# A change to a kernel

A Trainium2 kernel in raw Bass. Each change is traced through the code before it is run; then its result is given, and at the end why.

## The inputs

From the reference program:

~~~python
D_MODEL = 1024
BATCH = 1
SEQ = 2048
DEPTH = 2
N_META = 16
BLOCK = 128
ROPE_THETA = 10000.0
NORM_EPS = 1e-6
NEG_INF = -1e30
A_HEADS = 16
A_KV_HEADS = 2
A_HEAD_DIM = D_MODEL // A_HEADS
A_GROUP = A_HEADS // A_KV_HEADS
A_WINDOW = 128
A_Q_W = A_HEADS * A_HEAD_DIM
A_KV_W = A_KV_HEADS * A_HEAD_DIM
A_QKV = A_Q_W + 2 * A_KV_W
B_HEADS = 16
B_NOPE = 64
B_ROPE = 32
B_V = 64
B_Q_RANK = D_MODEL // 4
B_KV_RANK = D_MODEL // 8
B_IN = B_Q_RANK + B_KV_RANK + B_ROPE
N_GROUPS = 4
EXPERTS_PER_GROUP = 8
N_EXPERTS = N_GROUPS * EXPERTS_PER_GROUP
TOP_K = 2
D_EXPERT = D_MODEL // 4
MOE_BLOCK = 128
N_A_LAYERS = (DEPTH + 1) // 2
N_B_LAYERS = DEPTH // 2
kernel_name = "hybrid_swa_sink_mla_hier_moe_meta"
_drawn_inputs = setup_inputs
def setup_inputs(seed: int = 0) -> dict:
    key = jax.random.key(seed)
    ks = iter(jax.random.split(key, 32))
    f32 = jnp.float32
    def nrm(shape):
        return jax.random.normal(next(ks), shape, f32)
    def dense(shape, fan_in):
        return nrm(shape) * (fan_in ** -0.5)
    def gain(shape):
        return 1.0 + 0.02 * nrm(shape)
    return {
        "x": nrm((BATCH, SEQ, D_MODEL)),
        "meta_tokens": nrm((N_META, D_MODEL)),
        "attn_norm": gain((DEPTH, D_MODEL)),
        "ffn_norm": gain((DEPTH, D_MODEL)),
        "final_norm": gain((D_MODEL,)),
        "a_w_qkv": dense((N_A_LAYERS, D_MODEL, A_QKV), D_MODEL),
        "a_b_qkv": 0.02 * nrm((N_A_LAYERS, A_QKV)),
        "a_sinks": 0.5 * nrm((N_A_LAYERS, A_HEADS)),
        "a_w_o": dense((N_A_LAYERS, A_Q_W, D_MODEL), A_Q_W),
        "a_b_o": 0.02 * nrm((N_A_LAYERS, D_MODEL)),
        "b_w_in": dense((N_B_LAYERS, D_MODEL, B_IN), D_MODEL),
        "b_q_norm": gain((N_B_LAYERS, B_Q_RANK)),
        "b_kv_norm": gain((N_B_LAYERS, B_KV_RANK)),
        "b_w_uq": dense((N_B_LAYERS, B_Q_RANK, B_HEADS * (B_NOPE + B_ROPE)), B_Q_RANK),
        "b_w_ukv": dense((N_B_LAYERS, B_KV_RANK, B_HEADS * (B_NOPE + B_V)), B_KV_RANK),
        "b_w_o": dense((N_B_LAYERS, B_HEADS * B_V, D_MODEL), B_HEADS * B_V),
        "moe_w_group": dense((DEPTH, D_MODEL, N_GROUPS), D_MODEL),
        "moe_b_group": 0.01 * nrm((DEPTH, N_GROUPS)),
        "moe_w_router": dense((DEPTH, D_MODEL, N_EXPERTS), D_MODEL),
        "moe_b_router": 0.01 * nrm((DEPTH, N_EXPERTS)),
        "moe_w_gate": dense((DEPTH, N_EXPERTS, D_MODEL, D_EXPERT), D_MODEL),
        "moe_w_up": dense((DEPTH, N_EXPERTS, D_MODEL, D_EXPERT), D_MODEL),
        "moe_w_down": dense((DEPTH, N_EXPERTS, D_EXPERT, D_MODEL), D_EXPERT),
    }
def setup_inputs(seed=0):
    import zlib
    import numpy as np
    out = dict(_drawn_inputs(seed))
    spreads = {}
    factors = {'final_norm': 2.877,
     'a_sinks': 6.854,
     'b_q_norm': 5.696,
     'b_kv_norm': 6.176,
     'moe_b_group': 3.599}
    for name, (base, spread) in spreads.items():
        noise = np.random.default_rng([zlib.crc32(name.encode()), seed]).standard_normal(out[name].shape)
        drawn = base * np.exp(spread * noise) if base else spread * noise
        out[name] = __import__('jax').numpy.asarray(drawn.astype(out[name].dtype))
    for name, factor in factors.items():
        out[name] = (out[name] * factor).astype(out[name].dtype)
    return out
~~~

## The kernel

This version passes the check below. Parts that the changes do not touch are left out, as marked.

~~~python
import math
from contextlib import ExitStack
import concourse.bass as bass
import numpy as np
from concourse import mybir
F32 = mybir.dt.float32
F32R = mybir.dt.float32r
BF16 = mybir.dt.bfloat16
I32 = mybir.dt.int32
U32 = mybir.dt.uint32
ALU = mybir.AluOpType
ACT = mybir.ActivationFunctionType
AX = mybir.AxisListType
P = 128
D = 1024
DC = D // P
SEQ = 2048
META = 16
NT = 1 + SEQ // P
ROWS = NT * P
EPS = 1e-6
MASKED = -1e30
HEADS, HD = 16, 64
QW, KVW = HEADS * HD, 2 * HD
# ... lines 25 to 27 left out
QR, KVR, ROPE = D // 4, D // 8, 32
B_IN = QR + KVR + ROPE
QD = HD + ROPE
B_SCALE = QD ** -0.5
# ... lines 32 to 43 left out
class At:
# ... lines 45 to 51 left out
    def live(self, total=NT):
# ... lines 53 to 69 left out
def over_steps(eng, first, last, loop_from, loop_to, body, unroll=2):
# ... lines 71 to 78 left out
class Space:
# ... lines 80 to 85 left out
    def sb(self, name, shape, dt=F32):
        return self.ctx.enter_context(self.nc.sbuf_tensor(f"{self.tag}_{name}", shape, dt))
    def ps(self, name, shape, dt=F32):
        return self.ctx.enter_context(self.nc.psum_tensor(f"{self.tag}_{name}", shape, dt))
    def sem(self, name):
        self.taken.append(self.nc.alloc_semaphore(f"{self.tag}_{name}"))
        return self.taken[-1]
    def sems(self, name, k):
        return [self.sem(f"{name}{i}") for i in range(k)]
# ... lines 95 to 98 left out
def tile_at(i):
    return slice(i.c, i.c + 1) if i.turn is None else bass.ds(i.n, 1)
def bcast(vec, n):
    return vec.rearrange("(a n) -> a n", a=1).to_broadcast([P, n])
def attention_a(nc, io, dram):
    with ExitStack() as ctx:
        s = Space(nc, ctx, "aa")
        PAIRS = HEADS // 2
        NP = NT * PAIRS
# ... lines 108 to 112 left out
        ident = s.sb("ident", [P, P])
# ... lines 114 to 127 left out
        q_hi, q_lo = s.sb("q_hi", [P, 2, DC, P], F32R), s.sb("q_lo", [P, 2, DC, P], F32R)
        k_hi, k_lo = s.sb("k_hi", [P, 4, BAND], F32R), s.sb("k_lo", [P, 4, BAND], F32R)
        v = s.sb("v", [P, NT, KVW])
# ... lines 131 to 152 left out
        w_in = s.sems("w_in", NS)
        w_high, w_split = s.sem("w_high"), s.sem("w_split")
        x_in = s.sems("x_in", 2)
        cs_in = s.sems("cs_in", 2)
# ... lines 157 to 180 left out
        o_out = s.sems("o_out", 2)
        NCONST = 3
        def live(n):
            return 0 <= n < NT
# ... lines 185 to 188 left out
        with nc.Block() as block:
            @block.sync
            def _(sp):
                sp.dma_start(ident[:, :], io["ident"]).then_inc(early, 16)
# ... lines 193 to 222 left out
                for k in range(4):
                    for g in range(2):
                        at = META * (2 * k + g)
                        sp.dma_start(vmeta[at:at + META, k, HD * g:HD * g + HD], v[0:META, 0, HD * g:HD * g + HD]).then_inc(vm_ready, 16)
                for p in range(0, NT + 1):
# ... lines 228 to 233 left out
                for b in range(2):
                    sp.wait_ge(o_out[b], 16 * ((NT + 1 - b) // 2))
            @block.gpsimd
            def _(pool):
# ... lines 238 to 252 left out
                def rope(n, lo, heads):
                    hi = lo + heads * HD
                    cos = cs[:, n % 2, 0:HD].unsqueeze(1).to_broadcast([P, heads, HD])
                    nsin = cs[:, n % 2, HD:HD + HD // 2].unsqueeze(1).to_broadcast([P, heads, HD // 2])
                    sin = cs[:, n % 2, HD + HD // 2:2 * HD].unsqueeze(1).to_broadcast([P, heads, HD // 2])
# ... lines 258 to 264 left out
                def scale(H):
# ... lines 266 to 269 left out
                    for c in range(2):
                        band = heads[:, 4 * c:4 * c + 4, META:BAND]
                        nc.gpsimd.tensor_tensor(band, band, by[:, 4 * c:4 * c + 4].unsqueeze(2).to_broadcast([P, 4, 2 * P]), ALU.mult).then_inc(scaled, 1)
                    nc.gpsimd.tensor_tensor(pmeta[:, H % 2, :].rearrange("p (h k) -> p h k", k=META), heads[:, :, 0:META],
                                            by.unsqueeze(2).to_broadcast([P, 8, META]), ALU.mult).then_inc(scaled, 1)
                    pool.drain()
                for n in range(NT):
# ... lines 277 to 296 left out
                for H in range(2 * NT - 5, NH):
                    scale(H)
            @block.scalar
            def _(act):
# ... lines 301 to 313 left out
                def raise_q(n, b):
# ... lines 315 to 317 left out
                    nc.scalar.copy(q_hi[:, n % 2, 4 * b:4 * b + 4, :].rearrange("p c t -> p (c t)"), PRJ[:, :]).then_inc(qk_high, 1)
# ... lines 319 to 377 left out
            def _(dve):
# ... lines 379 to 382 left out
                def add(n, g):
# ... lines 384 to 387 left out
                    to, r = slice(512 * g, 512 * g + min(GW[g], QW + KVW - 512 * g)), rstd[:, n % 2:n % 2 + 1]
# ... lines 389 to 394 left out
                def lower_q(n, b):
                    dve.wait_ge(qk_high, 3 * n + 1 + b)
                    nc.vector.tensor_tensor(q_lo[:, n % 2, 4 * b:4 * b + 4, :].rearrange("p c t -> p (c t)"), PRJ[:, :],
                                            q_hi[:, n % 2, 4 * b:4 * b + 4, :].rearrange("p c t -> p (c t)").bitcast(F32), ALU.subtract).then_inc(qk_low, 1)
# ... lines 399 to 482 left out
            def _(pe):
                pe.wait_ge(early, 32)
                def flip_x(n, b):
# ... lines 486 to 493 left out
                    for c in range(4):
                        last = nc.tensor.transpose(PRJ[:, P * c:P * c + P], x[:, n % 2, 512 * b + P * c:512 * b + P * c + P], ident[:, :])
                    last.then_inc(flipped_x, 1)
                def project(n, g):
# ... lines 498 to 503 left out
                    to, w = PRJ[:, 0:GW[g]], slice(512 * g, 512 * g + GW[g])
# ... lines 505 to 511 left out
                def flip_q(n, b):
# ... lines 513 to 517 left out
                    for c in range(4):
                        last = nc.tensor.transpose(PRJ[:, P * c:P * c + P], qr[:, 512 * b + P * c:512 * b + P * c + P], ident[:, :])
                    last.then_inc(flipped_qk, 1)
                def flip_k(n):
                    pe.wait_ge(roped, 2 * n + 2)
                    pe.wait_ge(qk_low, 3 * n + 2)
                    nc.tensor.transpose(PRJ[:, 0:P], qr[:, QW:], ident[:, :]).then_inc(flipped_qk, 1)
# ... lines 525 to 536 left out
                for q in range(NP + 7):
                    n, k = divmod(q, PAIRS)
                    if q < NP:
# ... lines 540 to 545 left out
                        for c, (qs, ks) in enumerate(((q_hi, k_hi), (q_hi, k_lo), (q_lo, k_hi))):
# ... lines 547 to 552 left out
                    if 0 <= u < NP:
# ... lines 554 to 559 left out
                        for a in range(4):
                            g, b = divmod(a, 2)
                            last = nc.tensor.transpose(PT[:, i % 2, P * a:P * a + P], prob[:, H % 3, i, g, META + P * b:META + P * b + P], ident[:, :])
                        last.then_inc(flipped, 1)
                        if i == 3:
                            pe.wait_ge(scaled, 3 * H + 3)
                            pe.wait_ge(copied_dve, 3 * H + 2)
                            nc.tensor.transpose(PT[:, 0, 0:P], pmeta[:, H % 2, :], ident[:, :]).then_inc(flipped, 1)
# ... lines 568 to 592 left out
def project_and_route(nc, io, dram, keep, layer):
    with ExitStack() as ctx:
# ... lines 595 to 598 left out
        T = NT - skip
# ... lines 600 to 608 left out
        ident = s.sb("ident", [P, P])
# ... lines 610 to 617 left out
        info = s.sb("info", [P, NT, 7])
# ... lines 619 to 657 left out
        w_in = s.sems("w_in", 4)
# ... lines 659 to 663 left out
        o_in = s.sems("o_in", 2)
        res_in = s.sems("res_in", 2)
# ... lines 666 to 684 left out
        scattered = s.sems("scattered", 2)
        h_out = s.sems("h_out", 2)
        xn_out = s.sems("xn_out", 2)
        with nc.Block() as block:
            @block.sync
            def _(sp):
                def weights(c):
                    if c >= 4:
                        sp.wait_ge(w_split, c - 3)
                    if first:
                        for g in range(2):
                            at = QW // 2 * g + HD * c
                            sp.dma_start(wo[HD * g:HD * g + HD, c % 4, :], io["a_w_o"][0, at:at + HD, :]).then_inc(w_in[c % 4], 16)
# ... lines 698 to 729 left out
                def step(i):
                    if i.turn is None and i.c == 0:
# ... lines 732 to 738 left out
                        sp.dma_start(ident[:, :], io["ident"]).then_inc(early, 16)
# ... lines 740 to 834 left out
            def _(dve):
# ... lines 836 to 847 left out
                def route(j):
# ... lines 849 to 867 left out
                    nc.vector.tensor_tensor(picked[:, :, :], lg[:, 8:8 + EXPERTS].rearrange("p (g e) -> p g e", e=PER),
                                            ghot[:, :].unsqueeze(2).to_broadcast([P, GROUPS, PER]), ALU.mult)
                    dve.drain()
                    nc.vector.reduce_sum(el[:, :], picked[:, :, :].rearrange("p g e -> p e g"), AX.X)
# ... lines 872 to 882 left out
                    about = info[:, skip:NT, :][:, tile_at(j), :].rearrange("p a k -> p (a k)")
# ... lines 884 to 894 left out
                    nc.vector.tensor_scalar(keep["weights"][:, skip:NT, :][:, tile_at(j), :].rearrange("p a k -> p (a k)"), eexp[:, :], esum[:, :], None, ALU.mult)
                    dve.drain().then_inc(weighed, 1)
                def place_tile(j):
# ... lines 898 to 900 left out
                    about = info[:, skip:NT, :][:, tile_at(j), :].rearrange("p a k -> p (a k)")
# ... lines 902 to 943 left out
                nc.vector.reduce_sum(cnt[:, EXPERTS:EXPERTS + 1], junk[:, :], AX.X)
# ... lines 945 to 948 left out
            def _(pe):
# ... lines 950 to 956 left out
                def products(i, b, c):
                    w = slice(512 * b, 512 * b + 512)
# ... lines 959 to 978 left out
                def step(i):
# ... lines 980 to 982 left out
                    if j.live(T):
                        pe.wait_ge(xn_ready, j.count(1, 1))
                        for b in range(2):
                            if j.after(1):
                                pe.wait_ge(copied_x, j.back(1).count(2, 1 + b))
                            for c in range(4 * b, 4 * b + 4):
                                last = nc.tensor.transpose(TX[:, b, P * (c % 4):P * (c % 4) + P], xn[:, j.slot, P * c:P * c + P], ident[:, :])
# ... lines 990 to 1004 left out
def experts(nc, io, dram, keep, layer):
    with ExitStack() as ctx:
# ... lines 1007 to 1010 left out
        ident = s.sb("ident", [P, P])
# ... lines 1012 to 1041 left out
        slot_in = s.sems("slot_in", 4)
        sources = s.sem("sources")
        listed = s.sem("listed")
        gu_in = s.sems("gu_in", 4)
        d_in = s.sems("d_in", 4)
        x_in, xr_in = s.sems("x_in", 4), s.sems("xr_in", 4)
# ... lines 1048 to 1057 left out
        y_out = s.sems("y_out", 2)
# ... lines 1059 to 1065 left out
        with nc.Block() as block:
            @block.sync
            def _(sp):
                def slots_of(e):
# ... lines 1070 to 1072 left out
                    rest = pick(slots[:, P:CAP, :], e).unsqueeze(0).to_broadcast([QN, REST, 2])
                    sp.dma_start(slot[:, e.slot4, 1, :], rest).then_inc(slot_in[e.slot4], 16)
                def step(e):
                    if e.c == 0 and e.turn is None:
                        slots_of(e)
                        sp.dma_start(quarter[:, :], io["quarter"]).then_inc(early, 16)
                        sp.dma_start(ident[:, :], io["ident"]).then_inc(consts, 16)
# ... lines 1080 to 1090 left out
                    if layer == 1 and (e.c in (2, 3, 4, 5) if e.turn is None else e.c == 6):
                        t = (e.c + 4) if e.turn is None else e.turn
                        at = slice(t, t + 1) if e.turn is None else bass.ds(t, 1)
                        sp.dma_start(keep["h"][:, at, :].rearrange("p a d -> p (a d)"),
                                     dram["h"][P:ROWS, :].rearrange("(t p) d -> t p d", p=P)[at, :, :].rearrange("a p d -> (a p) d")
# ... lines 1096 to 1162 left out
            def _(dve):
# ... lines 1164 to 1180 left out
                def along(t, of, width):
                    return t.unsqueeze(2).to_broadcast([1, of, width])
                def across(t, of, width):
                    return t.unsqueeze(1).to_broadcast([1, of, width])
                def list_beyond(k):
# ... lines 1186 to 1191 left out
                    if k == 2:
                        nc.vector.reduce_sum(blocks[:, :], grid[:, :, 0:OVER], AX.X)
# ... lines 1194 to 1197 left out
                    if k == 5:
                        nc.vector.reduce_sum(upto[:, :], grid[:, :, :], AX.X)
# ... lines 1200 to 1202 left out
                    if k == 7:
                        nc.vector.reduce_sum(whose[:, :], grid[:, :, :], AX.X)
                    if k == 8:
                        nc.vector.tensor_tensor(grid[:, :, :], grid[:, :, :], across(blocks[:, :], BEYOND, EXPERTS), ALU.mult)
                    if k == 9:
                        nc.vector.reduce_sum(ahead[:, :], grid[:, :, :], AX.X)
# ... lines 1209 to 1253 left out
            def _(pe):
                pe.wait_ge(consts, 32)
                def step(e):
                    if e.live(EXPERTS):
                        pe.wait_ge(x_in[e.slot4], (e.uses4 + 1) * 16)
                        for b in range(2):
# ... lines 1260 to 1263 left out
                            for c in range(4 * b, 4 * b + 4):
                                last = nc.tensor.transpose(T[:, (b + e.c) % 2, P * (c % 4):P * (c % 4) + P], x[:, e.slot4, P * c:P * c + P], ident[:, :])
# ... lines 1266 to 1268 left out
                        for k in range(DC // QN):
                            last = nc.tensor.transpose(T[:, e.c % 2, P * k:P * k + P], xr[:, e.slot4, P * k:P * k + P], ident[:, :])
# ... lines 1271 to 1285 left out
                    if g.live(EXPERTS):
                        pe.wait_ge(d_split, g.count(1, 1))
                        pe.wait_ge(h_ready, g.count(1, 1))
                        for b in range(2):
                            if g.after(1):
                                pe.wait_ge(y_act if b else y_dve, g.count(2 if b else 1, 0))
                            for k in range(FC):
                                hi, lo = h_hi[:, g.slot, k, :], h_lo[:, g.slot, k, :]
                                w = slice(512 * b, 512 * b + 512)
# ... lines 1295 to 1306 left out
def combine_and_project_b(nc, io, dram, keep):
    with ExitStack() as ctx:
        s = Space(nc, ctx, "pb")
        win = s.sb("win", [P, DC, B_IN])
        wuq = s.sb("wuq", [P, QR // P, HEADS * QD])
# ... lines 1312 to 1314 left out
        wuq_hi, wuq_lo = s.sb("wuq_hi", [P, QR // P, HEADS * QD], F32R), s.sb("wuq_lo", [P, QR // P, HEADS * QD], F32R)
# ... lines 1316 to 1319 left out
        ident = s.sb("ident", [P, P])
# ... lines 1321 to 1338 left out
        q = s.sb("q", [P, 2, HEADS * QD])
        qrot = s.sb("qrot", [P, HEADS, ROPE])
        qT = s.sb("qT", [QD, 2, HEADS, P])
# ... lines 1342 to 1345 left out
        win_in = s.sems("win_in", 2)
        held = s.sem("held")
        passed = s.sem("passed")
        h_in, y_in, cs_in = s.sems("h_in", 2), s.sems("y_in", 2), s.sems("cs_in", 4)
# ... lines 1350 to 1372 left out
        h_out, k_out, v_out, q_out = (s.sems(n, 2) for n in ("h_out", "k_out", "v_out", "q_out"))
        def columns(i):
            if i.turn is None:
                return slice(0, META) if i.c == 0 else slice(META + (i.c - 1) * P, META + i.c * P)
            return bass.ds(i.n * P - (P - META), P)
        with nc.Block() as block:
            @block.sync
            def _(sp):
# ... lines 1381 to 1392 left out
                sp.dma_start(ident[:, :], io["ident"]).then_inc(ident_in, 16)
# ... lines 1394 to 1402 left out
                def step(i):
# ... lines 1404 to 1407 left out
                    if j.live():
# ... lines 1409 to 1427 left out
                        for to, at, end in pieces:
                            sp.dma_start(to, values[at:end]).then_inc(v_out[j.slot], 16)
# ... lines 1430 to 1438 left out
                over_steps(sp, 0, 3 + NT, 4, NT - 5, step, unroll=4)
                for b in range(2):
                    n = (NT + 1 - b) // 2
# ... lines 1442 to 1446 left out
            def _(pool):
                nc.gpsimd.memset(half[:, :], -0.5)
                pool.drain()
                def rope(x, rot, out, i, n):
                    t = cs[:, i.slot4, :]
                    e = ROPE // 2
                    cos, nsin, sin = (t[:, a:b].unsqueeze(1).to_broadcast([P, n, b - a]) for a, b in
# ... lines 1454 to 1460 left out
                def step(i):
                    k = i.back(2)
                    if k.live():
                        pool.wait_ge(q_act, k.count(2, 2))
                        pool.wait_ge(q_dve, k.count(1, 1))
                        x = q[:, k.slot, :].rearrange("p (h d) -> p h d", d=QD)[:, :, HD:QD]
# ... lines 1467 to 1489 left out
                over_steps(pool, -1, 2 + NT, 4, NT - 1, step, unroll=4)
            @block.scalar
            def _(act):
# ... lines 1493 to 1502 left out
                def step(i):
# ... lines 1504 to 1540 left out
                    if k.live():
                        for a in (0, 2):
# ... lines 1543 to 1545 left out
                            nc.scalar.copy(qT[:, k.slot, 4 * a:4 * a + 4, :].rearrange("p c t -> p (c t)"), B[0:QD, 4 + a, :]).then_inc(qT_act, 1)
# ... lines 1547 to 1550 left out
                over_steps(act, -1, 2 + NT, 4, NT - 1, step, unroll=4)
            @block.vector
            def _(dve):
# ... lines 1554 to 1582 left out
                def step(i):
# ... lines 1584 to 1613 left out
                    if k.live():
                        for a in (1, 3):
# ... lines 1616 to 1618 left out
                            nc.vector.tensor_copy(qT[:, k.slot, 4 * a:4 * a + 4, :].rearrange("p c t -> p (c t)"), B[0:QD, 4 + a, :]).then_inc(qT_dve, 1)
# ... lines 1620 to 1633 left out
                over_steps(dve, -1, 2 + NT, 4, NT - 1, step, unroll=4)
            @block.tensor
            def _(pe):
# ... lines 1637 to 1641 left out
                def step(i):
                    j, k = i.back(1), i.back(2)
                    if i.live():
                        pe.wait_ge(xn_ready, i.count(1, 1))
                        for b in range(2):
                            if i.after(2):
                                pe.wait_ge(q_dve if b else q_act, k.count(1 if b else 2, 1))
                            for cc in range(4 * b, 4 * b + 4):
                                last = nc.tensor.transpose(B[:, b, P * (cc % 4):P * (cc % 4) + P], xn[:, P * cc:P * cc + P], ident[:, :])
                            last.then_inc(flipped, 1)
                    if j.live():
# ... lines 1653 to 1655 left out
                        for b in range(2):
                            if j.after(2):
                                pe.wait_ge(qT_dve if b else qT_act, j.back(2).count(2, 1))
                            for cc in range(4):
                                at = P * (4 * b + cc)
                                last = nc.tensor.matmul(B[:, 4 + b, P * cc:P * cc + P], wuk[:, at:at + P], ckT[:, :], start=True, stop=True)
                            last.then_inc(kp, 1)
                        pe.wait_ge(c_low, j.count(1, 1))
                        for b in range(2):
                            if j.after(2):
                                pe.wait_ge(qT_dve if b else qT_act, j.back(2).count(2, 2))
                            w = slice(512 * b, 512 * b + 512)
# ... lines 1668 to 1677 left out
                    if k.live():
                        pe.wait_ge(roped, k.count(1, 1))
                        for a in range(4):
                            if j.live():
                                pe.wait_ge((k_act, k_dve, v_act, v_dve)[a], j.count(1, 1))
                            else:
                                pe.wait_ge((qT_act, qT_dve)[a % 2], k.back(1).count(2, 1 + a // 2))
                            for hh in range(4):
                                n = 4 * a + hh
                                last = nc.tensor.transpose(B[0:QD, 4 + a, P * hh:P * hh + P], q[:, k.slot, QD * n:QD * n + QD], ident[:, :])
                            last.then_inc(qflipped, 1)
                    if j.live():
                        for b in range(3):
                            if i.live():
                                pe.wait_ge(c_ready if b == 2 else x_low, i.count(1, 1) if b == 2 else i.count(2, 1 + b))
                            else:
                                pe.wait_ge(q_dve if b == 1 else q_act, j.back(1).count(1, 1) if b == 1 else j.back(1).count(2, 1 + b // 2))
                            for cc in range(2):
                                w = slice(512 * b, 512 * b + 512)
                                last = three(B[:, b, :], cT_hi[:, cc, :], cT_lo[:, cc, :], wuq_hi[:, cc, w], wuq_lo[:, cc, w], cc == 0, cc == 1)
                            last.then_inc(qp, 1)
                    if i.live():
                        pe.wait_ge(cn_ready, i.count(1, 1))
                        pe.wait_ge(kpe_ready, i.count(1, 1))
                        if i.after(1):
                            pe.wait_ge(c_low, j.count(1, 1))
                        for cc in range(3):
                            nc.tensor.transpose(B[:, 3, P * cc:P * cc + P], cn[:, i.slot, P * cc:P * cc + P], ident[:, :])
                        nc.tensor.transpose(B[0:ROPE, 3, 3 * P:4 * P], kpe[:, i.slot, :], ident[:, :]).then_inc(cflipped, 1)
                over_steps(pe, 0, 2 + NT, 4, NT - 1, step, unroll=4)
def attention_b(nc, io, dram):
    PAIRS = HEADS // 2
    CK = 4
    NG = (NT - 1) // 4
    RING = 6
    def tiles_of(g):
        return range(4 * g + 1, 4 * g + 5)
    def chunks_of(t):
        pieces = [(0, META)] + [(META + P * (b - 1), P) for b in range(1, t + 1)]
        return [(pieces[c][0], sum(n for _, n in pieces[c:c + CK])) for c in range(0, t + 1, CK)]
    units = []
    for p in range(PAIRS):
        for g in range(NG):
            units += [(p, g, b) for b in range(4 * g + 5)]
    NU = len(units)
    PU = NU // PAIRS
    opens = {(p, g): U for U, (p, g, b) in reversed(list(enumerate(units)))}
    closes = {(p, g): U for U, (p, g, b) in enumerate(units)}
    scans = []
    for p in range(PAIRS):
        for g in range(NG):
            for t in tiles_of(g):
                scans += [(p, g, t, c) for c in range(len(chunks_of(t)))]
    work = {U: [] for U in range(-1, NU + 8)}
    taken = 0
    for U in range(-1, NU):
        while taken < len(scans) and taken < (6 if U < 0 else min(U + 22, 2 * U + 9)):
            scan = scans[taken]
            work[U].append(("scan", *scan))
            taken += 1
            if taken == len(scans) or scans[taken][:2] != scan[:2]:
                p, g = scan[:2]
                at = work[U] if U < 0 else work[U + 1]
                at.append(("reduce", p, g))
                at.append(("shift", p, g))
                assert U < 0 or U + 1 < opens[p, g]
    for (p, g), U in closes.items():
        work[U + 4].append(("divide", p, g))
    jobs = [(U, job) for U in range(-1, NU + 8) for job in work[U] if job[0] != "reduce"]
    index = {job: j for j, (U, job) in enumerate(jobs)}
    shifts = [job for U, job in jobs if job[0] == "shift"]
    shift_count = {job[1:]: k + 1 for k, job in enumerate(shifts)}
    with ExitStack() as ctx:
        s = Space(nc, ctx, "ab")
        ident = s.sb("ident", [P, P])
        identb = s.sb("identb", [P, P], BF16)
        mask = s.sb("mask", [P, P], BF16)
        maskT = s.sb("maskT", [P, P], BF16)
        ones = s.sb("ones", [P, HD])
        q_hi, q_lo = s.sb("q_hi", [QD + 1, 2, 2, ROWS], F32R), s.sb("q_lo", [QD, 2, 2, ROWS], F32R)
        k_hi, k_lo = s.sb("k_hi", [QD + 1, 2, 2, KEYS], F32R), s.sb("k_lo", [QD, 2, 2, KEYS], F32R)
        v = s.sb("v", [P, 2, 2, NT, HD])
# ... lines 1760 to 1766 stand in the diff
        O = s.ps("O", [P, 2, 512])
        W = s.ps("W", [P, 2, 2, 512])
        consts = s.sem("consts")
        cleared = s.sem("cleared")
        raw_in = s.sems("raw_in", 2)
        first_in = s.sems("first_in", NG)
        v_in = s.sems("v_in", 2)
# ... lines 1774 to 1780 stand in the diff
        added = s.sem("added")
        o_ready = s.sem("o_ready")
        o_out = s.sems("o_out", 2)
        def width(U):
            p, g, b = units[U]
            return 512 - max(0, P * (b - 4 * g) - META)
        def depth(U):
            p, g, b = units[U]
            return P if b < 4 * g + 4 else META
        def raw_count(p):
            return 16 * (6 * (p % 2) + 4 * (p // 2))
        def split_piece(p, i):
            g, kind, h = i // 4, i // 2 % 2, i % 2
            if kind == 0:
                cols = slice(P * (4 * g + 1), P * (4 * g + 5))
                return q_hi[0:QD, p % 2, h, cols], q_lo[0:QD, p % 2, h, cols]
            cols = slice(META + 512 * g if g else 0, META + 512 * (g + 1))
            r = QD if p < 2 else HD
            return k_hi[0:r, p % 2, h, cols], k_lo[0:r, p % 2, h, cols]
        with nc.Block() as block:
            @block.sync
            def _(sp):
                def load_v(p):
                    b = p % 2
                    for h in range(2):
                        sp.dma_start(v[:, b, h, 0:NT - 1, :], dram["v"][2 * p + h, :, 0:NT - 1, :]).then_inc(v_in[b], 16)
                        sp.dma_start(v[0:META, b, h, NT - 1, :], dram["v"][2 * p + h, 0:META, NT - 1, :]).then_inc(v_in[b], 16)
                def load(p):
                    b = p % 2
                    if p >= 2:
                        sp.wait_ge(scored, 2 * PU * (p - 1))
                    for h in range(2):
                        sp.dma_start(k_lo[0:HD, b, h, :].bitcast(F32), dram["kT"][2 * p + h]).then_inc(raw_in[b], 16)
                        if p < 2:
                            sp.dma_start(k_lo[HD:QD, b, h, :].bitcast(F32), dram["kpeT"]).then_inc(raw_in[b], 16)
                        sp.dma_start(q_lo[:, b, h, P:ROWS].bitcast(F32), dram["qT"][2 * p + h][:, P:ROWS]).then_inc(raw_in[b], 16)
                    if p >= 2:
                        sp.wait_ge(summed, PU * (p - 1))
                    load_v(p)
                oT = dram["oT"].rearrange("(n r) d -> r n d", r=P)
                def load_first(g):
                    qs, ks = slice(P * (4 * g + 1), P * (4 * g + 5)), slice(META + 512 * g if g else 0, META + 512 * (g + 1))
                    for h in range(2):
                        sp.dma_start(q_lo[:, 0, h, qs].bitcast(F32), dram["qT"][h][:, qs]).then_inc(first_in[g], 16)
                        sp.dma_start(k_lo[0:HD, 0, h, ks].bitcast(F32), dram["kT"][h][:, ks]).then_inc(first_in[g], 16)
                        sp.dma_start(k_lo[HD:QD, 0, h, ks].bitcast(F32), dram["kpeT"][:, ks]).then_inc(first_in[g], 16)
                load_first(0)
                sp.dma_start(identb[:, :], io["identb"]).then_inc(consts, 16)
                sp.dma_start(mask[:, :], io["mask_b"]).then_inc(consts, 16)
                sp.dma_start(ident[:, :], io["ident"]).then_inc(consts, 16)
                sp.dma_start(maskT[:, :], io["mask_bT"]).then_inc(consts, 16)
                load_first(1)
                load_v(0)
                for g in range(2, NG):
                    load_first(g)
                load(1)
                for U in range(-1, NU + 8):
# ... lines 1838 to 1843 stand in the diff
                            sp.dma_start(oT[:, 4 * g + 1:4 * g + 5, P * p:P * p + P],
                                         o[:, g % 2, :].rearrange("r (n t) -> r n t", t=P)).then_inc(o_out[g % 2], 16)
                for b in range(2):
                    sp.wait_ge(o_out[b], 16 * PAIRS * NG // 2)
            @block.gpsimd
# ... lines 1849 to 1854 stand in the diff
                        nc.gpsimd.memset(k_hi[QD:QD + 1, b, h, :].bitcast(F32), 1.0)
                    pool.drain().then_inc(cleared, 1)
                def lower(p, i):
                    hi, lo = split_piece(p, i)
                    pool.wait_ge(high, 16 * p + i + 1)
                    nc.gpsimd.tensor_tensor(lo, lo.bitcast(F32), hi.bitcast(F32), ALU.subtract).then_inc(low, 1)
                    pool.drain()
                def add(U):
                    p, g, b = units[U]
                    G, n, r = (NG * p + g) % 2, width(U), depth(U)
                    pool.wait_ge(exped, 2 * U + 2)
                    to = acc[0:r, G, :, 512 - n:512]
                    if U == opens[p, g]:
                        if NG * p + g >= 2:
                            before = (p, g - 2) if g >= 2 else (p - 1, g + 2)
                            pool.wait_ge(filled, index[("divide", *before)] + 1)
                        nc.gpsimd.tensor_copy(to, pT[0:r, U % RING, :, 0:n]).then_inc(added, 1)
                    else:
                        nc.gpsimd.tensor_tensor(to, to, pT[0:r, U % RING, :, 0:n], ALU.add).then_inc(added, 1)
                    pool.drain()
                for i in range(4):
                    lower(0, i)
                for U in range(NU):
                    p, u = divmod(U, PU)
                    add(U)
                    if p == 0 and u in (0, 1, 2, 3, 5, 6, 7, 8, 14, 15, 16, 17):
                        lower(0, 4 + (0, 1, 2, 3, 5, 6, 7, 8, 14, 15, 16, 17).index(u))
                    begin = 10 if p else 13
                    if p + 1 < PAIRS and u >= begin and (u - begin) % 2 == 0 and u < begin + 32:
                        lower(p + 1, (u - begin) // 2)
            @block.scalar
            def _(act):
                def raise_(p, i):
                    hi, lo = split_piece(p, i)
                    if p == 0:
                        act.wait_ge(first_in[i // 4], 16 * 6)
                    else:
                        act.wait_ge(raw_in[p % 2], raw_count(p))
                    nc.scalar.copy(hi, lo.bitcast(F32)).then_inc(high, 1)
                for i in range(8):
                    raise_(0, i)
                for U in range(NU):
                    p, u = divmod(U, PU)
                    n, r = width(U), depth(U)
                    if U >= RING:
                        act.wait_ge(summed, U - RING + 1)
                        act.wait_ge(added, U - RING + 1)
                    for h in range(2):
                        act.wait_ge(scored, 2 * U + h + 1)
                        nc.scalar.activation(pT[0:r, U % RING, h, 0:n], S[0:r, h, 0:n], ACT.Exp, scale=B_SCALE).then_inc(exped, 1)
                    if p == 0 and u < 4:
                        for i in range(2):
                            raise_(0, 8 + 2 * u + i)
                    begin = 4 if p else 12
                    if p + 1 < PAIRS and begin <= u < begin + 8:
                        for i in range(2):
                            raise_(p + 1, 2 * (u - begin) + i)
            @block.vector
            def _(dve):
                dve.wait_ge(cleared, 1)
                def scan(j, p, g, t, c):
                    n = chunks_of(t)[c][1]
                    dve.wait_ge(filled, j + 1)
                    nc.vector.reduce_max(mx[:, :, t, c:c + 1].rearrange("p h a -> p (h a)"), W[:, j % 2, :, 0:n], AX.X).then_inc(emptied, 1)
                def reduce(p, g):
# ... lines 1920 to 1931 stand in the diff
                    dve.wait_ge(filled, j + 1)
                    dve.wait_ge(summed, closes[p, g] + 1)
                    if G >= 2:
                        dve.wait_ge(o_out[g % 2], 16 * (G // 2))
                    nc.vector.reciprocal(den[:, g % 2, :], W[:, j % 2, 0, :]).then_inc(emptied, 1)
                    dve.drain()
                    nc.vector.tensor_tensor(o[:, g % 2, :], O[:, g % 2, :], den[:, g % 2, :], ALU.mult).then_inc(o_ready, 1)
                for U in range(-1, NU + 8):
                    for job in work[U]:
                        kind, *at = job
                        if kind == "scan":
                            scan(index[job], *at)
                        if kind == "reduce":
                            reduce(*at)
                        if kind == "shift":
                            shift(index[job], *at)
                        if kind == "divide":
                            divide(index[job], *at)
            @block.tensor
            def _(pe):
                pe.wait_ge(consts, 16 * 4)
                pe.wait_ge(cleared, 1)
                def score(U):
                    p, g, b = units[U]
                    n, r = width(U), depth(U)
                    at = P * (4 * g + 5) - n
                    kb = slice(P * b, P * b + r)
                    if U == opens[1, 0]:
# ... lines 1960 to 1966 stand in the diff
                    for h in range(2):
                        to, qs = S[0:r, h, 0:n], slice(at, at + n)
                        if U >= 1:
                            pe.wait_ge(exped, 2 * U + h - 1)
                        nc.tensor.matmul(to, k_hi[:, p % 2, h, kb], q_hi[:, p % 2, h, qs], start=True, stop=False)
                        nc.tensor.matmul(to, k_hi[0:QD, p % 2, h, kb], q_lo[:, p % 2, h, qs], start=False, stop=False)
                        last = nc.tensor.matmul(to, k_lo[:, p % 2, h, kb], q_hi[0:QD, p % 2, h, qs], start=False, stop=not diagonal)
                        if diagonal:
                            last = nc.tensor.matmul(S[0:r, h, 0:m], identb[:, 0:r], maskT[:, skip:skip + m], start=False, stop=True)
                        last.then_inc(scored, 1)
                def room(j):
                    if j >= 2:
                        pe.wait_ge(emptied, j - 1)
                def scan(j, p, g, t, c):
                    lo, n = chunks_of(t)[c]
                    pe.wait_ge(high, 16 * p + 4 * (g + 1))
                    room(j)
                    diagonal = c == len(chunks_of(t)) - 1
                    for h in range(2):
                        last = nc.tensor.matmul(W[:, j % 2, h, 0:n], q_hi[0:QD, p % 2, h, P * t:P * t + P], k_hi[0:QD, p % 2, h, lo:lo + n],
                                                start=True, stop=not diagonal)
                    if diagonal:
                        d = min(P, n)
                        for h in range(2):
                            last = nc.tensor.matmul(W[:, j % 2, h, n - d:n], identb[:, :], mask[:, 0:d], start=False, stop=True)
                    last.then_inc(filled, 1)
# ... lines 1993 to 2003 stand in the diff
                    room(j)
                    for h in range(2):
                        last = nc.tensor.matmul(W[HD * h:HD * h + HD, j % 2, 0, :], ones[:, :], acc[:, G % 2, h, :], start=True, stop=True)
                    last.then_inc(filled, 1)
                def attend(U):
                    p, g, b = units[U]
                    n, r, G = width(U), depth(U), NG * p + g
                    pe.wait_ge(exped, 2 * U + 2)
                    if U == opens[p, g]:
                        pe.wait_ge(v_in[p % 2], 64 * (p // 2 + 1))
                        if G >= 2:
                            pe.wait_ge(o_ready, G - 1)
                    for h in range(2):
                        last = nc.tensor.matmul(O[HD * h:HD * h + HD, G % 2, 512 - n:512], v[0:r, p % 2, h, b, :], pT[0:r, U % RING, h, 0:n],
                                                start=(U == opens[p, g]), stop=(U == closes[p, g]), skip_group_check=True)
                    last.then_inc(summed, 1)
                for U in range(-1, NU + 8):
                    if 0 <= U < NU:
                        score(U)
                    for job in work[U]:
                        kind, *at = job
                        if kind == "scan":
                            scan(index[job], *at)
                        if kind == "shift":
                            shift(index[job], *at)
                        if kind == "divide":
                            divide(index[job], *at)
                    if U % 2:
                        for V in (U - 2, U - 1):
                            if 0 <= V < NU:
                                attend(V)
def experts_beyond(nc, io, dram, keep, layer):
    extra = keep["extra"]
    def entry(at, most):
        return nc.values_load(extra[0:1, at], min_val=0, max_val=most)
    n = entry(slice(0, 1), BEYOND)
    with nc.If(n > 0):
        with nc.Fori(0, BEYOND // 8) as o:
            with nc.If(n > o * 8):
                with nc.Fori(0, 8) as i:
                    at = o * 8 + i
                    with nc.If(n > at):
                        e = entry(bass.ds(at + 1, 1), EXPERTS - 1)
                        start = entry(bass.ds(at + (1 + BEYOND), 1), EXPERTS * STRIDE)
                        expert_block(nc, io, dram, layer, e, start)
def expert_block(nc, io, dram, layer, e, start):
    with ExitStack() as ctx:
        s = Space(nc, ctx, f"eb{layer}")
        ident = s.sb("ident", [P, P])
        wg = s.sb("wg", [P, DC, FE])
        wu = s.sb("wu", [P, DC, FE])
        wd = s.sb("wd", [P, FC, D])
        slot = s.sb("slot", [P, 2], I32)
        x = s.sb("x", [P, D])
        xT = s.sb("xT", [P, DC, P])
        act_g = s.sb("act_g", [P, FC, P])
        hT = s.sb("hT", [P, FC, P])
        y = s.sb("y", [P, D])
        T = s.ps("T", [P, 2, 512])
        G = s.ps("G", [P, 512])
        U = s.ps("U", [P, 512])
        Y = s.ps("Y", [P, 2, 512])
        ident_in, slot_in, gu_in, d_in, x_in = (s.sem(n) for n in ("ident_in", "slot_in", "gu_in", "d_in", "x_in"))
        flipped, copied, gated, silued, h_ready, downed, y_ready, y_out = (
            s.sem(n) for n in ("flipped", "copied", "gated", "silued", "h_ready", "downed", "y_ready", "y_out"))
        def of_expert(t):
            return t[bass.ds(e, 1)].rearrange("a p n -> (a p) n")
        with nc.Block() as block:
            @block.sync
            def _(sp):
                sp.dma_start(slot[:, :], dram["slot"][bass.ds(start, P), :]).then_inc(slot_in, 16)
                sp.dma_start(ident[:, :], io["ident"]).then_inc(ident_in, 16)
                for w, name in ((wg, "moe_w_gate"), (wu, "moe_w_up")):
                    sp.dma_start(w[:, :, :].rearrange("p c f -> p (c f)"),
                                 of_expert(io[name][layer].rearrange("e (p c) f -> e p (c f)", c=DC))).then_inc(gu_in, 16)
                sp.dma_start(wd[:, :, :].rearrange("p c f -> p (c f)"),
                             of_expert(io["moe_w_down"][layer].rearrange("e (p c) f -> e p (c f)", c=FC))).then_inc(d_in, 16)
            @block.gpsimd
            def _(pool):
                pool.wait_ge(slot_in, 16)
# ... lines 2084 to 2105 left out
            def _(pe):
                pe.wait_ge(ident_in, 16)
                pe.wait_ge(x_in, 16)
                for b in range(2):
                    for c in range(4 * b, 4 * b + 4):
                        last = nc.tensor.transpose(T[:, b, P * (c % 4):P * (c % 4) + P],
                                                   x[:, :].rearrange("p (q c) -> p c q", c=DC)[:, c, :], ident[:, :])
# ... lines 2113 to 2127 left out
def finish(nc, io, dram, keep, out):
    with ExitStack() as ctx:
# ... lines 2130 to 2132 left out
        h = s.sb("h", [P, NT - 1 - EARLY, D])
        y = s.sb("y", [P, 8, 2, D])
        hsq = s.sb("hsq", [P, D])
        ssq = s.sb("ssq", [P, NT - 1])
        rstd = s.sb("rstd", [P, NT - 1])
# ... lines 2138 to 2140 left out
        y_in = s.sems("y_in", 8)
# ... lines 2142 to 2146 left out
        xn_out = s.sems("xn_out", 4)
        NB = NT - 1
# ... lines 2149 to 2210 left out
def program(nc, io, out):
    dram = {}
    def scratch(name, shape, dt=F32):
        dram[name] = nc.dram_tensor(f"scratch_{name}", shape, dt, kind="Internal").ap()
# ... lines 2215 to 2219 left out
    scratch("qT", (HEADS, QD, ROWS))
    scratch("kT", (HEADS, HD, KEYS))
    scratch("kpeT", (ROPE, KEYS))
    scratch("v", (HEADS, P, NT, HD))
    with ExitStack() as ctx:
        s = Space(nc, ctx, "keep")
        keep = {"weights": s.sb("weights", [P, NT, 2]), "counts": s.sb("counts", [P, EXPERTS + 1]),
# ... lines 2227 to 2241 left out
def shape_constants():
    pos = np.zeros((NT, P), np.float32)
    pos[0, :META] = np.arange(META)
    pos[1:] = META + np.arange(SEQ).reshape(NT - 1, P)
# ... lines 2246 to 2263 left out
    return {
        "ident": np.eye(P, dtype=np.float32),
# ... lines 2266 to 2275 left out
        "info": info.reshape(NT, P, 7).transpose(1, 0, 2).reshape(P, 7 * NT),
    }
def kernel(**inputs):
# ... lines 2279 to 2288 left out
    io = {k[3:]: nc.dram_tensor(k, a.shape, mybir.dt.from_np(a.dtype), kind="ExternalInput").ap() for k, a in arrays.items()}
    out = nc.dram_tensor("out", (1, SEQ, D), F32, kind="ExternalOutput").ap()
# ... lines 2291 to 2293 left out
~~~

## The check

Each version is built for the chip and then run in the instruction-level simulator with its race detector on. The run must end, and the outputs must be finite and agree with the reference within bounds. A version can fail by a data race, a semaphore race, a deadlock, NaN or inf, wrong values, a read of memory that it has not written, or a refusal by the build. The simulator fills memory that was never written with NaN and refuses most reads of bytes that still belong to an earlier tile. The race detector takes semaphore waits and drains, with what follows from them, as order. Queue order serves between TensorE's matmuls and transposes, except in the row-tile case below; on another engine it does not order a compute instruction's write after an earlier compute instruction's read, whatever the distance. It also counts as data races, when nothing orders them, two engines on one PSUM bank and 32-partition quadrant, reads included; two matmuls from different row tiles of one tiling mode into one bank and quadrant; and two Pool instructions in which different Q7 cores both read or both write the same 16 partitions, the cores being counted from each operand's start partition. A wait on an engine's compute instruction covers its earlier compute instructions. Most reads of SBUF or PSUM bytes last written under another tensor's name are refused, padding included.

## Change 1, to the kernel above

~~~diff
--- before.py
+++ after.py
@@ -1760,7 +1760,8 @@
         pT = s.sb("pT", [P, RING, 2, 512])
         acc = s.sb("acc", [P, 2, 2, 512])
         mx = s.sb("mx", [P, 2, NT, NG + 1])
-        m = s.sb("m", [P, 2, NT])
+        m = s.sb("m", [P, P])
+        turned = s.sb("turned", [P, P], F32R)
         den = s.sb("den", [P, 2, 512])
         o = s.sb("o", [P, 2, 512])
         S = s.ps("S", [P, 2, 512])
@@ -1774,7 +1775,8 @@
         high, low = s.sem("high"), s.sem("low")
         filled, emptied = s.sem("filled"), s.sem("emptied")
         m_ready = s.sem("m_ready")
-        shifted = s.sem("shifted")
+        m_turned = s.sem("m_turned")
+        shifted = s.sems("shifted", NG)
         scored = s.sem("scored")
         exped = s.sem("exped")
         summed = s.sem("summed")
@@ -1838,6 +1840,12 @@
                     if U >= PU and U % PU == 0 and U // PU + 1 < PAIRS:
                         load(U // PU + 1)
                     for kind, p, *at in work[U]:
+                        if kind == "shift":
+                            g = at[0]
+                            sp.wait_ge(m_turned, shift_count[p, g])
+                            for h in range(2):
+                                sp.dma_start(q_hi[QD:QD + 1, p % 2, h, P * (4 * g + 1):P * (4 * g + 5)].bitcast(F32),
+                                             turned[32 * g + 4 * h:32 * g + 4 * h + 4, :].bitcast(F32)).then_inc(shifted[g], 16)
                         if kind == "divide":
                             g = at[0]
                             sp.wait_ge(o_ready, NG * p + g + 1)
@@ -1849,6 +1857,7 @@
             def _(pool):
                 nc.gpsimd.memset(mx[:, :, :, :], -3e38)
                 nc.gpsimd.memset(ones[:, :], 1.0)
+                nc.gpsimd.memset(m[:, :], 0.0)
                 pool.drain()
                 for b in range(2):
                     for h in range(2):
@@ -1920,12 +1929,13 @@
                     t0, t1 = 4 * g + 1, 4 * g + 5
                     dve.drain()
                     for h in range(2):
-                        last = nc.vector.reduce_max(m[:, h, t0:t1], mx[:, h, t0:t1, 0:g + 2], AX.X)
+                        last = nc.vector.reduce_max(m[:, 32 * g + 4 * h:32 * g + 4 * h + 4], mx[:, h, t0:t1, 0:g + 2], AX.X)
                     last.then_inc(m_ready, 1)
                 def shift(j, p, g):
                     dve.wait_ge(filled, j + 1)
-                    cols = slice(P * (4 * g + 1), P * (4 * g + 5))
-                    nc.vector.tensor_scalar(q_hi[QD:QD + 1, p % 2, :, cols], W[QD:QD + 1, j % 2, :, :], -1.0, None, ALU.mult).then_inc(shifted, 1)
+                    if NG * p + g >= NG:
+                        dve.wait_ge(shifted[g], 32 * p)
+                    nc.vector.tensor_scalar(turned[32 * g:32 * g + 8, :], W[32 * g:32 * g + 8, j % 2, 0, 0:P], -1.0, None, ALU.mult).then_inc(m_turned, 1)
                     dve.drain().then_inc(emptied, 1)
                 def divide(j, p, g):
                     G = NG * p + g
@@ -1960,7 +1970,7 @@
                         pe.wait_ge(cleared, 2)
                     if U == opens[p, g]:
                         pe.wait_ge(low, 16 * p + 4 * (g + 1))
-                        pe.wait_ge(shifted, shift_count[p, g])
+                        pe.wait_ge(shifted[g], 32 * (p + 1))
                     diagonal = b >= 4 * g
                     skip = META if b == 4 * g else 0
                     m = min(n, P - skip)
@@ -1993,11 +2003,7 @@
                 def shift(j, p, g):
                     pe.wait_ge(m_ready, NG * p + g + 1)
                     room(j)
-                    for h in range(2):
-                        for k in range(4):
-                            one = m[:, h, 4 * g + 1 + k:4 * g + 2 + k]
-                            last = nc.tensor.transpose(W[:, j % 2, h, P * k:P * k + P], one.to_broadcast([P, P]), ident[:, :])
-                    last.then_inc(filled, 1)
+                    nc.tensor.transpose(W[:, j % 2, 0, 0:P], m[:, :], ident[:, :]).then_inc(filled, 1)
                 def divide(j, p, g):
                     G = NG * p + g
                     pe.wait_ge(added, closes[p, g] + 1)
~~~

### Trace

1. The hunks, in order.
 - `m` goes from `[P, 2, NT]` to `[P, P]`; `turned` `[P, P]` F32R is new.
 - The single `shifted` becomes `NG` = 4 semaphores, and `m_turned` is new.
 - SP gains, per shift job, a wait on `m_turned` and two DMAs from `turned` to row `QD` = 96 of `q_hi`, incrementing `shifted[g]`.
 - Pool gains a memset of `m`.
 - DVE `reduce` writes `m` columns `32g+4h` to `32g+4h+3`; DVE `shift` reads `W[32g:32g+8, j%2, 0, 0:P]` and writes `turned`.
 - PE `score` waits `shifted[g]` at `32 * (p + 1)`.
 - PE `shift` shrinks from eight transposes to one.

2. Layout. The transpose puts column `32g+4h+k` of `m` on partition `32g+4h+k` of W. `reduce` filled that column with the maxima of tile `t0+k` = `4g+1+k` for head `h`. Rows `32g+4h` to `+3` of `turned`, read row by row, are therefore 512 negated maxima for tiles `4g+1` to `4g+4`. The destination columns are `P*(4g+1)` to `P*(4g+5)`. For g=3, h=1 the rows are 100 to 103 and the columns 1664 to 2175, inside `ROWS` = 2176. The removed form gave every W row the same maxima and used row 96, so the values agree.

3. Are unwritten bytes of `m` transposed? At the first shift only columns 0 to 7 hold maxima. `nc.gpsimd.memset(m[:, :], 0.0)` stands before `pool.drain()` and the later `pool.drain().then_inc(cleared, 1)`; DVE and PE both start with a wait on `cleared`. All 128 columns are finite by the first transpose, and later ones hold zeros or old maxima. The name `m` assigned inside `score` is local to that function, so PE `shift` still sees the buffer.

4. PE now reads all of `m`; can DVE be writing another group's columns? `at.append(("reduce", p, g))` is followed at once by the shift of the same group. DVE runs `reduce(p,g)`, then `shift`, whose `dve.wait_ge(filled, j + 1)` waits for that very transpose. The next `reduce` is behind this wait. In the other direction `pe.wait_ge(m_ready, NG * p + g + 1)` covers both `h` writes, since the increment is on the last.

5. Operand legality. DVE reads and writes 8 partitions at 0, 32, 64 or 96, 128 elements each, one PSUM tensor input, SBUF output. The transpose is fp32 `[128,128]` into the first 512 bytes of one bank. W is 4 banks (`2*2*512` fp32), and S, O, W take 2+2+4 = 8 banks, unchanged. The DMA bitcasts both sides to F32, so it does not cast; the Trainium skill's DMA page ties casts to the GpSimd path, and SP may issue this one. DVE has already written the value as F32R, as the old instruction did.

6. DMA shapes: the source is `[4, 128]`, the destination `[1, 512]`. Would the build insist on equal shapes? Both hold 512 elements, and each side's partitions come from dim 0, as the Trainium skill's DMA rules ask. In `experts` a passing DMA sends `to_broadcast([QN, REST, 2])` to `slot[:, e.slot4, 1, :]`, apparently a two-dim target of the same size, but that tile's declaration is left out. This stays a modest doubt, with no printed refusal.

7. W recycling. PE `room(j)` waits `emptied >= j - 1`, one increment per job. DVE `shift` puts `m_turned` on the tensor_scalar and `emptied` on the drain after it, still one per job. Job j+2 on the same bank pair waits for that drain, so neither a bank conflict nor a miscount follows.

8. `turned` reuse. For p=0 nothing precedes. For p=1, g=2, DVE waits `shifted[2] >= 32`, the full sum of the two p=0 DMAs at 16 each; for p=7 it waits 224. The read by DMA is thus finished before the overwrite. Different g occupy disjoint partitions, so a DMA in flight for g=0 does not meet a write for g=1. SP reads only after `sp.wait_ge(m_turned, shift_count[p, g])`, where `shift_count` follows job order, which is DVE's order.

9. Can `shifted[g]` be satisfied by mixed increments? PE wants `32 * (p + 1)`. The p+1 DMAs cannot be issued until DVE has seen `32 * (p + 1)`, so when PE's wait passes, both DMAs of p have landed. The skill's warning that two DMAs sharing one semaphore mislead concerns partial counts; here the wait takes the complete total of the pair.

10. `q_hi` row 96 reuse two pairs later. The DMA for p follows `m_turned`, which follows DVE's wait on `filled`, which follows the PE transpose. Pair p-2's scores are earlier PE matmuls, since PU = 5+9+13+17 = 44 and scans run at most about 22 units ahead. TensorE matmuls complete in program order, so those reads are finished. ACT writes only rows `0:QD`, leaving row 96 alone.

11. Does SP's strict order now deadlock? First trip: `work[-1]` takes six scans, five of them (0,0), so shift (0,0) is there. SP has issued all initial loads and `load(1)`, then waits `m_turned` 1, which needs only PE's iteration -1. Score(0) comes after. For (0,1), 14 scans are reached at U=3, its shift is in iteration 4, and `opens[0,1]` = 5. The assertion keeps every shift in an iteration before its opening score.

12. A middle trip: at U=44, `load(2)` waits `scored` 88 and `summed` 44. Unit 43 is attended in PE iteration 45, so SP is held until then. PE needs score(44), whose shift (1,0) lies about twenty units earlier, and score(45), which opens nothing. DVE's waits on `shifted[g]` concern the preceding pair, issued before this point. Divides come at offsets 8, 17, 30 and 47, and their `o_out` waits name outputs two groups back. No wait in iterations 44 or 45 needs an SP action behind the load, and U=88 onward repeats this. On the last trips no shift remains, only divides. The cycle suspected here does not form.

13. Space: `m` grows from 136 to 512 bytes and `turned` adds 512, so 888 bytes per partition. The printed tiles, with `KEYS` taken as 2064, come to about 197,288 bytes against roughly 212,992; part of `keep` is left out. Five semaphores replace one through `s.sem`, so they enter `taken` like the rest.

14. Weighing: no data race, count error or circular wait was found. The riskiest new access is PE's read of the whole `m`, closed by `dve.wait_ge(filled, j + 1)` ahead of the next `reduce`; next is the overwrite of `turned`, closed by `dve.wait_ge(shifted[g], 32 * p)`. The residual doubt is the build's view of the four-row to one-row DMA. The forecast is that the version passes.

Verdict before the run: it passes the check (chance of passing: 82 in 100).

### Result

The version passed the check. It also gave the right result on a Trainium2 chip.

## Why change 1 passed

A near version was refused by the build:

~~~text
ValueError: only gpsimd can initiate dmas that cast (dtypes that differ, or float32r to float32r), but attempted to cast in_=AP(tensor=SBTensorHandle(name='ab_turned', shape=VecI64([128, 128]), dtype=dt.float32r, base_partition=0, manual_sbuf_range=None, manual_base_name=None, donated_from=None), offset=0, ap=[[128, 4], [1, 128]], const_val=None, runtime_checks=(), dep_tracking_offset=None) to out=AP(tensor=SBTensorHandle(name='ab_q_hi', shape=VecI64([97, 2, 2, 2176]), dtype=dt.float32r, base_partition=0, manual_sbuf_range=None, manual_base_name=None, donated_from=None), offset=835712, ap=[[8704, 1], [1, 512]], const_val=None, runtime_checks=(), dep_tracking_offset=None)
[cut]
~~~

From that version to this one:

~~~diff
--- before.py
+++ after.py
@@ -1777,5 +1777,5 @@
         m_ready = s.sem("m_ready")
         m_turned = s.sem("m_turned")
-        shifted = s.sem("shifted")
+        shifted = s.sems("shifted", NG)
         scored = s.sem("scored")
         exped = s.sem("exped")
@@ -1845,6 +1845,6 @@
                             sp.wait_ge(m_turned, shift_count[p, g])
                             for h in range(2):
-                                sp.dma_start(q_hi[QD:QD + 1, p % 2, h, P * (4 * g + 1):P * (4 * g + 5)],
-                                             turned[32 * g + 4 * h:32 * g + 4 * h + 4, :]).then_inc(shifted, 16)
+                                sp.dma_start(q_hi[QD:QD + 1, p % 2, h, P * (4 * g + 1):P * (4 * g + 5)].bitcast(F32),
+                                             turned[32 * g + 4 * h:32 * g + 4 * h + 4, :].bitcast(F32)).then_inc(shifted[g], 16)
                         if kind == "divide":
                             g = at[0]
@@ -1935,5 +1935,5 @@
                     dve.wait_ge(filled, j + 1)
                     if NG * p + g >= NG:
-                        dve.wait_ge(shifted, 32 * (NG * (p - 1) + g + 1))
+                        dve.wait_ge(shifted[g], 32 * p)
                     nc.vector.tensor_scalar(turned[32 * g:32 * g + 8, :], W[32 * g:32 * g + 8, j % 2, 0, 0:P], -1.0, None, ALU.mult).then_inc(m_turned, 1)
                     dve.drain().then_inc(emptied, 1)
@@ -1971,5 +1971,5 @@
                     if U == opens[p, g]:
                         pe.wait_ge(low, 16 * p + 4 * (g + 1))
-                        pe.wait_ge(shifted, 32 * shift_count[p, g])
+                        pe.wait_ge(shifted[g], 32 * (p + 1))
                     diagonal = b >= 4 * g
                     skip = META if b == 4 * g else 0
~~~

The place most easily broken is the DMA from `turned` into row `QD` of `q_hi`. Both buffers are `F32R`, and SP issues the DMA. The near version passed them without a bitcast, and the build refused it: "only gpsimd can initiate dmas that cast (dtypes that differ, or float32r to float32r)". The message names `ab_turned` and `ab_q_hi`. In this version both operands of that DMA carry `.bitcast(F32)`, so source and destination are float32 and nothing is cast. The rule comes from the message, and the Trainium skill's DMA page agrees: a float32r source is read as float32, so a float32r destination always casts, and casting belongs to GpSimd.

The near version differs also in its counting: one `shifted` for every group. That build stopped first, so this was not run. With `shifted[g]`, pair p+1's two DMAs for g follow DVE's `dve.wait_ge(shifted[g], 32 * p)` at its own p, so `pe.wait_ge(shifted[g], 32 * (p + 1))` can be met only by both DMAs of pair p. With a single semaphore, a later group's increments could likely have helped fill an earlier total.

`m` is cleared before `cleared`, and `dve.wait_ge(filled, j + 1)` keeps the next `reduce` behind PE's read of all 128 columns.

The trace in hindsight. The forecast was right. Step 5 decided it, since "The DMA bitcasts both sides to F32, so it does not cast" is the point on which the near version was refused; step 9 closes the semaphore by its full total.

Step 12 is false in "about twenty units earlier": shift (1,0) needs 49 scans, reached at U = 27 by `U + 22`, so it stands in `work[28]`, 16 units before 44. Its conclusion stands.

Step 6 guessed at a tile left out, and step 13 took `KEYS` as 2064 with part of `keep` unseen. The result settles both doubts: the build accepts the `[4, 128]` to `[1, 512]` DMA, and the space suffices.

To carry over. When a change moves a float32r row by a DMA issued from SP, check that both sides are bitcast to float32, and that each wait on the DMAs' semaphore is a total only the awaited DMAs can reach.
